# A change to a kernel

A Trainium2 kernel in Tile. Each change is traced through the code before it is run; then its result is given, and at the end why.

## The inputs

From the reference program:

~~~python
D_MODEL = 1024
BATCH = 1
SEQ = 256
DEPTH = 2
EPS = 1e-6
A_HEADS = 8
A_DHEAD = 64
A_QK = A_HEADS * 2 * A_DHEAD
A_V = A_HEADS * 2 * A_DHEAD
Q_BLOCK = 128
M_HEADS = 8
M_DQK = 64
M_DV = 128
M_QK = M_HEADS * M_DQK
M_V = M_HEADS * M_DV
CONV_K = 4
CHUNK = 64
F_BIAS_OFFSET = 3.0
D_FF = 2816
FFN_SCALE = 0.5
SPLIT_SIZES = [A_QK, A_QK, A_V, M_QK, M_QK, M_V, M_V, M_HEADS, M_HEADS, 2 * D_MODEL]
SPLIT_IDX = [int(v) for v in np.cumsum(SPLIT_SIZES)[:-1]]
C_IN = int(sum(SPLIT_SIZES))
kernel_name = "hybrid_diffattn_mlstm_macaron"
_drawn_inputs = setup_inputs
def setup_inputs(seed: int = 0) -> dict:
    key = jax.random.key(seed)
    ks = iter(jax.random.split(key, 32))
    L = DEPTH
    def nrm(shape, scale):
        return scale * jax.random.normal(next(ks), shape, jnp.float32)
    def gain(shape):
        return 1.0 + nrm(shape, 0.05)
    return {
        "x": nrm((BATCH, SEQ, D_MODEL), 1.0),
        "ffn1_norm_pre": gain((L, D_MODEL)),
        "ffn1_w_gu": nrm((L, D_MODEL, 2 * D_FF), D_MODEL ** -0.5),
        "ffn1_w_down": nrm((L, D_FF, D_MODEL), D_FF ** -0.5),
        "ffn1_norm_post": gain((L, D_MODEL)),
        "mix_norm_pre": gain((L, D_MODEL)),
        "w_in": nrm((L, D_MODEL, C_IN), D_MODEL ** -0.5),
        "attn_lam_q1": nrm((L, A_DHEAD), 0.1),
        "attn_lam_k1": nrm((L, A_DHEAD), 0.1),
        "attn_lam_q2": nrm((L, A_DHEAD), 0.1),
        "attn_lam_k2": nrm((L, A_DHEAD), 0.1),
        "attn_norm_w": gain((L, 2 * A_DHEAD)),
        "conv_w": nrm((L, CONV_K, 2 * M_QK), CONV_K ** -0.5),
        "conv_b": nrm((L, 2 * M_QK), 0.02),
        "igate_b": nrm((L, M_HEADS), 0.1),
        "fgate_b": F_BIAS_OFFSET + nrm((L, M_HEADS), 0.5),
        "mlstm_norm_w": gain((L, M_HEADS, M_DV)),
        "w_proj_a": nrm((L, A_V, D_MODEL), A_V ** -0.5),
        "w_proj_m": nrm((L, M_V, D_MODEL), M_V ** -0.5),
        "gate_b": nrm((L, 2 * D_MODEL), 0.01),
        "w_out": nrm((L, D_MODEL, D_MODEL), D_MODEL ** -0.5),
        "mix_norm_post": gain((L, D_MODEL)),
        "ffn2_norm_pre": gain((L, D_MODEL)),
        "ffn2_w_gu": nrm((L, D_MODEL, 2 * D_FF), D_MODEL ** -0.5),
        "ffn2_w_down": nrm((L, D_FF, D_MODEL), D_FF ** -0.5),
        "ffn2_norm_post": gain((L, D_MODEL)),
    }
def setup_inputs(seed=0):
    import zlib
    import numpy as np
    out = dict(_drawn_inputs(seed))
    spreads = {}
    factors = {'attn_lam_q2': 3.45, 'conv_b': 3.218, 'igate_b': 64.0, 'gate_b': 8.0}
    for name, (base, spread) in spreads.items():
        noise = np.random.default_rng([zlib.crc32(name.encode()), seed]).standard_normal(out[name].shape)
        drawn = base * np.exp(spread * noise) if base else spread * noise
        out[name] = __import__('jax').numpy.asarray(drawn.astype(out[name].dtype))
    for name, factor in factors.items():
        out[name] = (out[name] * factor).astype(out[name].dtype)
    return out
~~~

## The kernel

This version passes the check below. Parts that the changes do not touch are left out, as marked.

~~~python
import heapq
import math
from contextlib import ExitStack
import concourse.bass as bass
import concourse.tile as tile
from concourse import mybir
from concourse.masks import make_identity
from concourse._compat import with_exitstack
F32 = mybir.dt.float32
F32R = mybir.dt.float32r
BF16 = mybir.dt.bfloat16
AF = mybir.ActivationFunctionType
ALU = mybir.AluOpType
AX = mybir.AxisListType
P = 128
D = 1024
KD = D // P
T = 2
FF = 2816
FC = 256
NCH = FF // FC
# ... lines 22 to 28 stand in the diff
TR_NS = 107
ATT_STEP0 = 7000
ATT_STEP1 = 5000
REC_STEP = 3500
# ... lines 33 to 74 stand in the diff
    def _push(self, wait, gen, task):
        heapq.heappush(self.heap, (self.now + wait, self.count, gen, task))
        self.count += 1
    def step(self):
        ready, _, gen, task = heapq.heappop(self.heap)
        self.now = max(self.now, ready)
        try:
            cost, wait = next(gen)
        except StopIteration:
            task[0] = True
            return
        self.now += cost
        self._push(wait, gen, task)
    def ran(self, n):
# ... lines 89 to 94 stand in the diff
@with_exitstack
def kernel_body(ctx: ExitStack, tc: tile.TileContext, I, out):
# ... lines 97 to 104 stand in the diff
    raw_pool = ctx.enter_context(tc.tile_pool(name="raw", bufs=RAW_BUFS))
    hi_pool = ctx.enter_context(tc.tile_pool(name="whi", bufs=W_BUFS))
    lo_pool = ctx.enter_context(tc.tile_pool(name="wlo", bufs=W_BUFS))
    w4 = ctx.enter_context(tc.tile_pool(name="w4", bufs=5))
    wb = ctx.enter_context(tc.tile_pool(name="wb", bufs=2))
    w2 = ctx.enter_context(tc.tile_pool(name="w2", bufs=4))
    w1 = ctx.enter_context(tc.tile_pool(name="w1", bufs=6))
    sm = ctx.enter_context(tc.tile_pool(name="sm", bufs=3))
    acc = ctx.enter_context(tc.tile_pool(name="acc", bufs=4, space=bass.MemoryType.PSUM))
    mm = ctx.enter_context(tc.tile_pool(name="mm", bufs=2, space=bass.MemoryType.PSUM))
    tr = ctx.enter_context(tc.tile_pool(name="tr", bufs=2, space=bass.MemoryType.PSUM))
# ... lines 116 to 121 stand in the diff
        for c in range(NCH):
            for kp in range(KD // 2):
                src = [(guv[:, 2 * kp + j, :, c * FC:(c + 1) * FC], (j,)) for j in range(2)]
                W.add((l, n, "gu", c, kp), src, (2, 2, FC))
            for k in range(2 * c - 2, 2 * c if c < NCH - 1 else 2 * NCH):
                if k >= 0:
                    W.add((l, n, "dn", k), [(dn[k * P:(k + 1) * P, :], ())], (D,))
    C0 = dict(q=0, k=1024, v=2048, mq=3072, mk=3584, mv=4096, mo=5120, gate=6144, gl=6160)
    CHUNKS = [("q", 0), ("k", 0), ("va", 0), ("vg", 0), ("q", 1), ("k", 1), ("v", 1), ("mq", 0), ("mk", 0),
              ("mv", 0), ("mv", 1), ("mo", 0), ("mo", 1)]
    GLC = [("gl", 0), ("gl", 1), ("gl", 2), ("gl", 3)]
    SHAPES = {"va": (4, 256), "vg": (3, 272)}
    def add_chunk(l, c):
        w = I["w_in"][l].rearrange("(k p) c -> p k c", p=P)
        nk, n = SHAPES.get(c[0], (2, 512))
# ... lines 137 to 160 left out
    first_row = const.tile([KD, P], F32, name="first_row")
    for hh in range(2):
# ... lines 163 to 168 left out
    ident = const.tile([P, P], F32, name="ident")
# ... lines 170 to 184 left out
    cols = const.tile([P, L * COLS], F32, name="cols")
    lamn = const.tile([P, L], F32, name="lamn")
    gbias = const.tile([P, L, 2 * H], F32, name="gbias")
    def small_operands():
        rows = sm.tile([L * COLS, P], F32, tag="rows", name="rows", bufs=1)
        lamv = w2.tile([P, L, 4, 64], F32, tag="w2", name="lamv")
# ... lines 191 to 201 left out
        pc = tr.tile([P, 512], F32, tag="tr", name="pcols")
        nc.tensor.transpose(out=pc[:, :L * COLS], in_=rows, identity=ident[:L * COLS, :L * COLS])
        nc.vector.tensor_copy(cols, pc[:, :L * COLS])
        for l in range(L):
# ... lines 206 to 209 left out
            prod = w1.tile([P, 2, 64], F32, tag="w1", name=f"prod{l}")
            lv = lamv[:, l].rearrange("p (a b) d -> p a b d", b=2)
            nc.vector.tensor_tensor(prod, lv[:, :, 0, :], lv[:, :, 1, :], op=ALU.mult)
            nc.vector.reduce_sum(dots, prod, axis=AX.X)
            ex = sm.tile([P, 2], F32, tag="dots", name=f"lamexp{l}", bufs=2)
            nc.gpsimd.tensor_tensor(ex, econst[:, 0:2], dots, op=ALU.pow)
            nc.vector.scalar_tensor_tensor(lamn[:, l:l + 1], ex[:, 1:2], -lam_init, ex[:, 0:1],
                                           op0=ALU.add, op1=ALU.subtract)
        yield 107, 0
    def row(ap, nm):
# ... lines 220 to 234 stand in the diff
    def transposes(src, g, nm):
        pt = tr.tile([P, 4, P], F32, tag="tr", name=f"{nm}p{g}")
        for j in range(4):
            k = 4 * g + j
# ... lines 239 to 248 stand in the diff
            junk = w2.tile([P, 512], BF16, tag="junk", name=f"{nm}_j{hh}", bufs=2)
            nc.scalar.activation(junk, src[:, 512 * hh:512 * hh + 512], AF.Square, scale=scale,
                                 accum_out=ss[:, hh:hh + 1])
        return ss
    def rsqrt(dst, ss, eps, nm):
        v = sm.tile([P, 1], F32, tag="rv", name=f"{nm}_v")
        nc.gpsimd.tensor_scalar(v, ss[:, 0:1], ss[:, 1:2], eps, op0=ALU.add, op1=ALU.add)
        nc.gpsimd.tensor_tensor(dst, v, nhalf[:, 0:1], op=ALU.pow)
    def inverse_rms(t, rt, nm):
        ss = squares(x[:, t, :], 1.0 / 32.0, nm, range(2))
        rsqrt(rt[:, t:t + 1], ss, EPS, nm)
    class Sublayer:
        def __init__(self, i, post, pre):
            self.post_row, self.pre_row = post, pre
            self.nm = f"s{i + 1}"
        def begin(self):
            self.post = self.pre = None
            if self.pre_row is not None:
                self.rt = sm.tile([P, T], F32, tag="rt", name=f"{self.nm}rt", bufs=2)
                self.xT, self.tasks = [None] * T, [None] * T
        def load(self):
            self.post = row(self.post_row, f"{self.nm}post")
            if self.pre_row is not None:
                self.pre = row(self.pre_row, f"{self.nm}pre")
        def prepare(self, t):
            if self.pre is not None:
                self.xp = w4.tile([P, D], F32, tag="w4", name=f"{self.nm}xp{t}")
                for hh in range(2):
                    s = slice(512 * hh, 512 * hh + 512)
                    nc.vector.tensor_tensor(self.xp[:, s], x[:, t, s], self.pre[:, s], op=ALU.mult)
            self.yw = w4.tile([P, D], F32, tag="w4", name=f"{self.nm}yw{t}")
            self.xw = w4.tile([P, D], F32, tag="w4", name=f"{self.nm}xw{t}") if self.pre is not None else None
# ... lines 281 to 288 left out
        def finish(self, t):
            r = sm.tile([P, 1], F32, tag="rr", name=f"{self.nm}r{t}")
            rsqrt(r, self.ss, 4.0 * EPS, f"{self.nm}y{t}")
            hs = [slice(512 * hh, 512 * hh + 512) for hh in range(2)]
            yw = self.yw
            def update(s):
                nc.vector.scalar_tensor_tensor(x[:, t, s], yw[:, s], r, x[:, t, s], op0=ALU.mult, op1=ALU.add)
            if self.pre is None:
                for s in hs:
# ... lines 298 to 321 stand in the diff
        for hh in halves:
            c = slice(512 * hh, 512 * hh + 512)
            mm3(y[hh], s, (w[0][:, c], w[1][:, c]), first, last)
    def dense_tail(ys, n, ks, operand, weights, prepare, half, finish):
        for t in range(T):
# ... lines 327 to 345 stand in the diff
                    flow.need(sub_in.tasks[t])
                xh, xl = sub_in.xT[t]
# ... lines 348 to 374 stand in the diff
                   lambda t, y, hh: so.half(t, y, hh, 1.0 / 16.0), so.finish)
    def mix(l, sub_in, so):
        cb = l * COLS
        rt = sub_in.rt
        rq = sm.tile([P, T], F32, tag="rq", name=f"rq{l}", bufs=2)
        rh = sm.tile([P, T], F32, tag="rh", name=f"rh{l}", bufs=2)
        def chunk(c, handle):
            nk, n = SHAPES.get(c[0], (2, 512))
            for t in range(T):
                if c == CHUNKS[0]:
                    flow.need(sub_in.tasks[t])
                    nc.vector.tensor_scalar_mul(rq[:, t:t + 1], rt[:, t:t + 1], 0.125)
                    nc.vector.tensor_scalar_mul(rh[:, t:t + 1], rt[:, t:t + 1], 0.5)
# ... lines 388 to 394 stand in the diff
            ys = [new_y(f"{n}{l}_{t}") for t in range(T)]
# ... lines 396 to 406 stand in the diff
        joins = {}
# ... lines 408 to 423 stand in the diff
        nMl = sm.tile([H, 384], F32R, tag="nMl", name=f"nMl{l}", bufs=1)
        gtok = sm.tile([P, T, H], F32, tag="gtok", name=f"gtok{l}", bufs=1)
        em = sm.tile([P, T, H], F32, tag="em", name=f"em{l}", bufs=1)
        def gates():
            def s16(nm):
                return sm.tile([P, T, H], F32, tag="s16", name=f"{nm}{l}", bufs=8)
            fg = gsb[:, :, H:]
# ... lines 431 to 457 stand in the diff
                nc.vector.tensor_scalar_mul(nMh[:, dst], M[:, src], -1.0)
                nc.vector.scalar_tensor_tensor(nMl[:, dst], M[:, src], -1.0, nMh[:, dst].bitcast(F32),
# ... lines 460 to 476 stand in the diff
                nc.scalar.activation(dst, ps[:, 0:256], AF.Copy, scale=rt[:, t:t + 1])
                if half:
                    nc.vector.scalar_tensor_tensor(gsb[:, t, :], ps[:, 256:272], rt[:, t:t + 1], gbias[:, l, :],
                                                   op0=ALU.mult, op1=ALU.add)
            return handle
        def v1(t, ps):
# ... lines 483 to 494 stand in the diff
            joins[key] = joins.get(key, 0) + 1
            if joins[key] == n:
                tasks[key] = flow.spawn(then, wait)
        def attend(h, o):
            g, hh = divmod(h, 4)
# ... lines 500 to 524 stand in the diff
            nc.vector.scalar_tensor_tensor(ratio, sums[:, :, 0], lamn[:, l:l + 1], rec[:, :, 1],
                                           op0=ALU.mult, op1=ALU.mult)
            a = w1.tile([P, 3, P], F32, tag="w1", name=f"a{nm}")
            nc.vector.scalar_tensor_tensor(a[:, 0, :], p0[:, 1, :], ratio[:, 0:1], p0[:, 0, :],
# ... lines 529 to 559 stand in the diff
                for jp in range(2):
                    pt = tr.tile([P, 2, T * P], F32, tag="tr", name=f"{c[0]}p{l}_{jp}")
                    for j in range(2):
                        for t in range(T):
# ... lines 564 to 569 stand in the diff
                    for j in range(2):
                        i = base + 2 * jp + j
                        w[j] = [cols[:, cb + 8 * n + i:cb + 8 * n + i + 1] for n in range(4)]
                        bias = cols[:, cb + 32 + i:cb + 33 + i]
# ... lines 574 to 593 stand in the diff
            nc.gpsimd.memset(mv[g][:, :, :, P:], 1.0)
            def handle(t, ps):
                nc.scalar.activation(mv[g][:, t, :, 0:P], ps.rearrange("p (h d) -> p h d", h=4), AF.Copy,
                                     scale=rt[:, t:t + 1])
            return handle
        def recur(h):
            g, hh = divmod(h, 4)
            nm = f"{l}_{h}"
            A, S = (acc.tile([P, 512], F32, tag="acc", name=f"{n}{nm}") for n in ("zA", "zS"))
            nc.tensor.matmul(A[:, 0:384], lhsT=sel[0][:, h:h + 1].broadcast_to([H, P]), rhs=nMh, start=True, stop=False)
            nc.tensor.matmul(A[:, 0:384], lhsT=sel[0][:, h:h + 1].broadcast_to([H, P]), rhs=nMl, start=False, stop=True)
            r = slice(64 * (h % 2), 64 * (h % 2) + 64)
# ... lines 606 to 625 stand in the diff
            rc = sm.tile([P, T], F32, tag="rc", name=f"rc{nm}")
            nc.vector.reciprocal(rc, dn)
            if g not in hm:
                hm[g] = bt(f"hm{l}_{g}").rearrange("p (t h v) -> p t h v", t=T, h=4)
# ... lines 630 to 653 stand in the diff
                nc.scalar.activation(mo[g][:, t].rearrange("p h d -> p (h d)"), ps, AF.Tanh, scale=rh[:, t:t + 1])
                if t == 1:
                    join(("ym", g), 2, gated(g), 1000)
            return handle
        def spread(first, heads, start, step):
            for i, h in enumerate(heads):
                flow.spawn(first(h), start + step * i)
# ... lines 661 to 697 left out
        def to_ma(t, y, hh):
            s = slice(512 * hh, 512 * hh + 512)
            nc.scalar.copy(ma[t][:, s], y)
        def ma_tile(t):
            ma[t] = bt(f"ma{l}_{t}")
        dense_tail(*proj("w_proj_a", lambda t, k: tuple(z[:, t, k % 4, :] for z in yaT[k // 4]), [(), ()]),
# ... lines 704 to 719 stand in the diff
            if i < 2:
# ... lines 721 to 726 stand in the diff
        def merge(t, y, hh):
            s = slice(512 * hh, 512 * hh + 512)
            nc.vector.scalar_tensor_tensor(u[t][:, s], gm[t][:, s], 1.0, y, op0=ALU.add, op1=ALU.mult)
            nc.vector.tensor_tensor(u[t][:, s], u[t][:, s], ma[t][:, s], op=ALU.add)
        def merge_done(t):
            mT[t] = new_xT(t, f"mT{l}")
# ... lines 733 to 741 left out
    for i, (l, n) in enumerate(order):
        after = order[i + 1] if i + 1 < len(order) else None
        subs.append(Sublayer(i, I[norms[n][1]][l], I[norms[after[1]][0]][after[0]] if after else None))
    sub = Sublayer(-1, None, I["ffn1_norm_pre"][0])
# ... lines 746 to 766 stand in the diff
        so.begin()
        if n == 1:
            mix(l, sub, so)
        else:
            ffn(l, 1 if n == 0 else 2, sub, so)
        sub = so
# ... lines 773 to 795 left out
~~~

## The check

Each version is built for the chip and then run in the instruction-level simulator with its race detector on. The run must end, and the outputs must be finite and agree with the reference within bounds. A version can fail by a data race, a semaphore race, a deadlock, NaN or inf, wrong values, a read of memory that it has not written, or a refusal by the build. The simulator fills memory that was never written with NaN and refuses most reads of bytes that still belong to an earlier tile. Tile gives a tile its slot at its first write; tiles of one tag take their slots in the order in which the code first writes them, while other ready work may be reordered; a deadlock over slots is found when the kernel is built. The race detector takes semaphore waits and drains, with what follows from them, as order. Queue order serves between TensorE's matmuls and transposes, except in the row-tile case below; on another engine it does not order a compute instruction's write after an earlier compute instruction's read, whatever the distance. It also counts as data races, when nothing orders them, two engines on one PSUM bank and 32-partition quadrant, reads included; two matmuls from different row tiles of one tiling mode into one bank and quadrant; and two Pool instructions in which different Q7 cores both read or both write the same 16 partitions, the cores being counted from each operand's start partition. A wait on an engine's compute instruction covers its earlier compute instructions. Most reads of SBUF or PSUM bytes last written under another tensor's name are refused, padding included.

## Change 1, to the kernel above

~~~diff
--- before.py
+++ after.py
@@ -22,7 +22,7 @@
 H = 8
 EPS = 1e-6
 NEG = -1e30
-AHEAD = 4
+PACE = 1500
 RAW_BUFS = 5
 W_BUFS = 8
 MM_NS = 216
@@ -33,42 +33,60 @@
 COLS = 49
 class WeightStream:
     def __init__(self, nc, raw, hi, lo):
-        self.nc, self.raw, self.hi, self.lo = nc, raw, hi, lo
-        self.specs, self.index, self.done, self.next = [], {}, {}, 0
+        self.nc, self.raw_pool, self.hi, self.lo = nc, raw, hi, lo
+        self.specs, self.index, self.left, self.raws, self.done = [], {}, [], {}, {}
+        self.loaded = self.split = self.retired = 0
+        self.last = 0
     def add(self, key, src, dims):
         self.index[key] = len(self.specs)
         self.specs.append((src, dims))
-    def _emit(self, i):
+        self.left.append(T * math.prod(dims))
+    def _view(self, tile, dims):
+        names = "abc"[: len(dims)]
+        flat = tile[:, :math.prod(dims)]
+        return flat.rearrange(f"p ({' '.join(names)}) -> p {' '.join(names)}", **dict(zip(names, dims)))
+    def load_to(self, n):
+        while self.loaded < min(n, len(self.specs)):
+            i = self.loaded
+            src, dims = self.specs[i]
+            self.raws[i] = self.raw_pool.tile([P, D], F32, tag="raw", name=f"raw{i}")
+            dst = self._view(self.raws[i], dims)
+            for s, part in src:
+                self.nc.sync.dma_start(out=dst[(slice(None),) + part], in_=s)
+            self.loaded += 1
+    def split_to(self, n):
         nc = self.nc
-        src, dims = self.specs[i]
-        n = math.prod(dims)
-        names = "abc"[: len(dims)]
-        pat = f"p ({' '.join(names)}) -> p {' '.join(names)}"
-        sizes = dict(zip(names, dims))
-        raw = self.raw.tile([P, D], F32, tag="raw", name=f"raw{i}")
-        for s, part in src:
-            dst = raw[:, :n].rearrange(pat, **sizes)
-            nc.sync.dma_start(out=dst[(slice(None),) + part], in_=s)
-        hi = self.hi.tile([P, D], F32R, tag="whi", name=f"whi{i}")
-        lo = self.lo.tile([P, D], F32R, tag="wlo", name=f"wlo{i}")
-        step = n // 2 if i < 2 else n
-        for at in range(0, n, step):
-            c = slice(at, at + step)
-            nc.scalar.copy(hi[:, c], raw[:, c])
-            nc.vector.tensor_tensor(lo[:, c], raw[:, c], hi[:, c].bitcast(F32), op=ALU.subtract)
-        self.done[i] = (hi[:, :n].rearrange(pat, **sizes), lo[:, :n].rearrange(pat, **sizes))
-    def load_to(self, n):
-        while self.next < min(n, len(self.specs)):
-            self._emit(self.next)
-            self.next += 1
-    def get(self, key):
+        while self.split < min(n, len(self.specs)):
+            i = self.split
+            dims = self.specs[i][1]
+            m = math.prod(dims)
+            self.load_to(i + 1)
+            raw = self.raws.pop(i)
+            hi = self.hi.tile([P, D], F32R, tag="whi", name=f"whi{i}")
+            lo = self.lo.tile([P, D], F32R, tag="wlo", name=f"wlo{i}")
+            step = m // 2 if i < 2 else m
+            for at in range(0, m, step):
+                c = slice(at, at + step)
+                nc.scalar.copy(hi[:, c], raw[:, c])
+                nc.vector.tensor_tensor(lo[:, c], raw[:, c], hi[:, c].bitcast(F32), op=ALU.subtract)
+            self.done[i] = (self._view(hi, dims), self._view(lo, dims))
+            self.split += 1
+            self.load_to(self.split + RAW_BUFS)
+    def tick(self, now):
+        while self.retired < len(self.left) and self.left[self.retired] <= 0:
+            self.retired += 1
+        if now >= self.last + PACE and self.split < self.retired + W_BUFS:
+            self.split_to(self.split + 1)
+            self.last = now
+    def get(self, key, used):
         i = self.index[key]
-        self.load_to(i + AHEAD + 1)
+        self.split_to(i + 1)
+        self.left[i] -= used
         return self.done[i]
 class Flow:
-    def __init__(self):
-        self.now, self.heap, self.count = 0, [], 0
-    def spawn(self, gen, wait):
+    def __init__(self, weights):
+        self.now, self.heap, self.count, self.weights = 0, [], 0, weights
+    def spawn(self, gen, wait=0):
         task = [False]
         self._push(wait, gen, task)
         return task
@@ -89,6 +107,7 @@
         self.now += MM_NS * n
         while self.heap and self.heap[0][0] <= self.now:
             self.step()
+        self.weights.tick(self.now)
     def need(self, *tasks):
         while not all(t[0] for t in tasks):
             self.step()
@@ -97,8 +116,7 @@
     nc = tc.nc
     x_in = I["x"]
     L = I["w_in"].shape[0]
-    ctx.enter_context(tc.manual_schedule(engines={mybir.EngineType.PE}))
-    flow = Flow()
+    ctx.enter_context(tc.manual_schedule(engines={mybir.EngineType.PE, mybir.EngineType.Activation, mybir.EngineType.DVE}))
     const = ctx.enter_context(tc.tile_pool(name="const", bufs=1))
     big = ctx.enter_context(tc.tile_pool(name="big", bufs=13))
     xtp = ctx.enter_context(tc.tile_pool(name="xtp", bufs=1))
@@ -116,6 +134,7 @@
     def bt(nm, dt=F32, n=D):
         return big.tile([P, n], dt, tag="big", name=nm)
     W = WeightStream(nc, raw_pool, hi_pool, lo_pool)
+    flow = Flow(W)
     def add_ffn(l, n):
         gu, dn = I[f"ffn{n}_w_gu"][l], I[f"ffn{n}_w_down"][l]
         guv = gu.rearrange("(k p) (g f) -> p k g f", p=P, g=2)
@@ -220,15 +239,18 @@
         b = wb.tile([P, D], F32, tag="wb", name=nm)
         nc.sync.dma_start(out=b, in_=ap.partition_broadcast(P))
         return b
-    def split_out(dst_h, dst_l, src):
+    def split_out(dst_h, dst_l, src, ns):
         nc.scalar.copy(dst_h, src)
+        yield 0, 250 + ns
         nc.vector.tensor_tensor(dst_l, src, dst_h.bitcast(F32), op=ALU.subtract)
     def columns_split_out(dst_h, dst_l, src, w, nm):
         s = w2.tile([P, 4, P], F32, tag="w2", name=nm)
         nc.vector.tensor_tensor(s, src, w.unsqueeze(2).broadcast_to([P, 4, P]), op=ALU.mult)
-        split_out(dst_h, dst_l, s)
+        yield 0, 800
+        yield from split_out(dst_h, dst_l, s, 480)
     def scaled_split_out(dst_h, dst_l, src, w):
         nc.scalar.activation(dst_h, src, AF.Copy, scale=w)
+        yield 0, 800
         nc.vector.scalar_tensor_tensor(dst_l, src, w, dst_h.bitcast(F32), op0=ALU.mult, op1=ALU.subtract)
     def new_xT(t, nm):
         return tuple(xtp.tile([P, KD, P], F32R, tag=f"xT{p}{t}", name=f"{nm}{p}{t}") for p in "hl")
@@ -239,10 +261,15 @@
             nc.tensor.transpose(out=pt[:, j, :], in_=src[:, k * P:(k + 1) * P], identity=ident)
         return pt
     def transposed(src, xT, nm):
+        pts = []
         for g in range(2):
-            pt = transposes(src, g, nm)
-            split_out(xT[0][:, 4 * g:4 * g + 4, :], xT[1][:, 4 * g:4 * g + 4, :], pt)
-            yield 4 * TR_NS, 1200
+            pts.append(transposes(src, g, nm))
+            yield 4 * TR_NS, 200
+            nc.scalar.copy(xT[0][:, 4 * g:4 * g + 4, :], pts[g])
+        for g in range(2):
+            yield 0, 400
+            hi = xT[0][:, 4 * g:4 * g + 4, :]
+            nc.vector.tensor_tensor(xT[1][:, 4 * g:4 * g + 4, :], pts[g], hi.bitcast(F32), op=ALU.subtract)
     def squares(src, scale, nm, halves):
         ss = sm.tile([P, 2], F32, tag="ss", name=f"{nm}_ss")
         for hh in halves:
@@ -298,24 +325,30 @@
                     update(s)
                     nc.sync.dma_start(out=out[0, t * P:(t + 1) * P, s], in_=x[:, t, s])
                 return
-            for s in hs:
-                nc.vector.scalar_tensor_tensor(self.xw[:, s], self.xw[:, s], r, self.xp[:, s],
-                                               op0=ALU.mult, op1=ALU.add)
-            xw, xT = self.xw, new_xT(t, f"{self.nm}xT")
+            xw, xp, xT = self.xw, self.xp, new_xT(t, f"{self.nm}xT")
             def task():
+                yield 0, 1600
+                for s in hs:
+                    nc.vector.scalar_tensor_tensor(xw[:, s], xw[:, s], r, xp[:, s], op0=ALU.mult, op1=ALU.add)
+                yield 0, 900
                 yield from transposed(xw, xT, f"{self.nm}xT{t}")
+            def rest():
                 for s in hs:
                     update(s)
+                    yield 0, 900
                 inverse_rms(t, self.rt, f"{self.nm}n{t}")
             self.xT[t] = xT
-            self.tasks[t] = flow.spawn(task(), 2700)
+            self.tasks[t] = flow.spawn(task())
+            flow.spawn(rest(), 6500)
     def mm3(ps, s, w, first, last):
         sh, sl = s
         wh, wl = w
         nc.tensor.matmul(ps, lhsT=sh, rhs=wh, start=first, stop=False)
+        flow.ran(1)
         nc.tensor.matmul(ps, lhsT=sh, rhs=wl, start=False, stop=False)
+        flow.ran(1)
         nc.tensor.matmul(ps, lhsT=sl, rhs=wh, start=False, stop=last)
-        flow.ran(3)
+        flow.ran(1)
     def new_y(nm):
         return [acc.tile([P, 512], F32, tag="acc", name=f"{nm}_{hh}") for hh in range(2)]
     def dense(y, s, w, first, last, halves=(0, 1)):
@@ -327,19 +360,25 @@
             prepare(t)
             for hh in range(2):
                 for k in ks:
-                    dense(ys[t], operand(t, k), weights(k), k == 0, k == n - 1, (hh,))
+                    dense(ys[t], operand(t, k), weights(k, 512), k == 0, k == n - 1, (hh,))
                 half(t, ys[t][hh], hh)
             finish(t)
     def ffn(l, n, sub_in, so):
         ys = [new_y(f"y{l}{n}_{t}") for t in range(T)]
         hT = {}
         tasks = {}
-        def hidden(c, t, hh):
+        def hidden(c, t, ps, rt):
+            sg = w1.tile([P, FC], F32, tag="w1", name=f"sg{l}{n}_{c}_{t}")
+            nc.scalar.activation(sg, ps[:, 0:FC], AF.Silu, scale=rt)
+            yield 0, 600
+            hh = w1.tile([P, FC], F32, tag="w1", name=f"hh{l}{n}_{c}_{t}")
+            nc.vector.scalar_tensor_tensor(hh, ps[:, FC:], rt, sg, op0=ALU.mult, op1=ALU.mult)
+            yield 0, 900
             pt = tr.tile([P, 2, P], F32, tag="tr", name=f"hp{l}{n}_{c}_{t}")
             for j in range(2):
                 nc.tensor.transpose(out=pt[:, j, :], in_=hh[:, j * P:(j + 1) * P], identity=ident)
-            split_out(hT[c][0][:, t], hT[c][1][:, t], pt)
-            yield 2 * TR_NS, 0
+            yield 2 * TR_NS, 200
+            yield from split_out(hT[c][0][:, t], hT[c][1][:, t], pt, 264)
         def gu(c):
             for t in range(T):
                 if c == 0:
@@ -348,27 +387,23 @@
                 rt = sub_in.rt[:, t:t + 1]
                 ps = mm.tile([P, 512], F32, tag="mm", name=f"gu{l}{n}_{c}_{t}")
                 for k in range(KD):
-                    w = [p[:, k % 2].rearrange("p g f -> p (g f)") for p in W.get((l, n, "gu", c, k // 2))]
+                    w = [p[:, k % 2].rearrange("p g f -> p (g f)") for p in W.get((l, n, "gu", c, k // 2), 2 * FC)]
                     mm3(ps, (xh[:, k, :], xl[:, k, :]), w, k == 0, k == KD - 1)
                 if t == 0:
                     hT[c] = [big.tile([P, T, 2, P], F32R, tag="big", name=f"hT{p}{l}{n}_{c}") for p in "hl"]
-                sg = w1.tile([P, FC], F32, tag="w1", name=f"sg{l}{n}_{c}_{t}")
-                nc.scalar.activation(sg, ps[:, 0:FC], AF.Silu, scale=rt)
-                hh = w1.tile([P, FC], F32, tag="w1", name=f"hh{l}{n}_{c}_{t}")
-                nc.vector.scalar_tensor_tensor(hh, ps[:, FC:], rt, sg, op0=ALU.mult, op1=ALU.mult)
-                tasks[c, t] = flow.spawn(hidden(c, t, hh), 2500)
+                tasks[c, t] = flow.spawn(hidden(c, t, ps, rt))
         def operand(t, k):
             c, j = divmod(k, 2)
             flow.need(tasks[c, t])
             return hT[c][0][:, t, j, :], hT[c][1][:, t, j, :]
-        def weights(k):
-            return W.get((l, n, "dn", k))
+        def weights(k, used):
+            return W.get((l, n, "dn", k), used)
         for c in range(NCH):
             gu(c)
             if 1 <= c < NCH - 1:
                 for k in (2 * c - 2, 2 * c - 1):
                     for t in range(T):
-                        dense(ys[t], operand(t, k), weights(k), k == 0, False)
+                        dense(ys[t], operand(t, k), weights(k, D), k == 0, False)
             if c == 0:
                 so.load()
         dense_tail(ys, 2 * NCH, range(2 * NCH - 4, 2 * NCH), operand, weights, so.prepare,
@@ -388,7 +423,7 @@
                 xh, xl = sub_in.xT[t]
                 ps = mm.tile([P, 512], F32, tag="mm", name=f"in{l}_{c[0]}{c[1]}_{t}")
                 for k in range(KD):
-                    w = [p[:, k % nk] for p in W.get((l, "in", c, k // nk))]
+                    w = [p[:, k % nk] for p in W.get((l, "in", c, k // nk), n)]
                     mm3(ps[:, :n], (xh[:, k, :], xl[:, k, :]), w, k == 0, k == KD - 1)
                 handle(t, ps)
         def proj(n, sT, tasks):
@@ -396,11 +431,11 @@
             def operand(t, k):
                 flow.need(*tasks[t])
                 return sT(t, k)
-            def weights(k):
-                return W.get((l, n, k))
+            def weights(k, used):
+                return W.get((l, n, k), used)
             for t in range(T):
                 for k in range(KD // 2):
-                    dense(ys[t], operand(t, k), weights(k), k == 0, False)
+                    dense(ys[t], operand(t, k), weights(k, D), k == 0, False)
             return ys, KD, range(KD // 2, KD), operand, weights
         qT, kT, v, qk, mv, hm, mo, sel = ({} for _ in range(8))
         yaT, ymT = {}, {}
@@ -408,16 +443,17 @@
         tasks = {}
         def to_T(dst, scale, g, nm):
             dst[g] = bt(f"{nm}T{l}_{g}").rearrange("p (h q) -> p h q", h=4)
-            def turn(t, s):
+            def turn(t, ps):
+                s = w2.tile([P, 512], F32, tag="w2", name=f"{nm}{l}_{g}_{t}")
+                nc.scalar.activation(s, ps, AF.Copy, scale=scale[:, t:t + 1])
+                yield 0, 1100
                 pt = tr.tile([P, 4, P], F32, tag="tr", name=f"{nm}p{l}_{g}_{t}")
                 for j in range(4):
                     nc.tensor.transpose(out=pt[:, j, :], in_=s[:, j * P:(j + 1) * P], identity=ident)
+                yield 4 * TR_NS, 200
                 nc.vector.tensor_copy(dst[g][:, :, t * P:(t + 1) * P], pt)
-                yield 4 * TR_NS, 600
             def handle(t, ps):
-                s = w2.tile([P, 512], F32, tag="w2", name=f"{nm}{l}_{g}_{t}")
-                nc.scalar.activation(s, ps, AF.Copy, scale=scale[:, t:t + 1])
-                tasks[nm, g, t] = flow.spawn(turn(t, s), 2500)
+                tasks[nm, g, t] = flow.spawn(turn(t, ps))
             return handle
         gsb = sm.tile([P, T, 2 * H], F32, tag="gsb", name=f"gsb{l}", bufs=1)
         nMh = sm.tile([H, 384], F32R, tag="nMh", name=f"nMh{l}", bufs=1)
@@ -431,27 +467,33 @@
             na, e, d, s, s2, a, b, lf = (s16(n) for n in ("na", "ge", "gd", "gs", "gs2", "ga", "gb", "glf"))
             nc.vector.scalar_tensor_tensor(na, fg, -1.0, fg, op0=ALU.mult, op1=ALU.min)
             nc.gpsimd.tensor_tensor(e, econst.rearrange("p (t h) -> p t h", t=T), na, op=ALU.pow)
+            yield 0, 3500
             nc.vector.tensor_scalar_add(d, e, 2.0)
             nc.vector.reciprocal(d, d)
             nc.vector.tensor_tensor(s, e, d, op=ALU.mult)
+            yield 0, 300
             nc.vector.tensor_tensor(s2, s, s, op=ALU.mult)
             nc.vector.tensor_scalar_mul(a, s2, 1.0 / 15.0)
             for n in (13, 11, 9, 7, 5, 3):
+                yield 0, 300
                 nc.vector.scalar_tensor_tensor(b, a, 1.0 / n, s2, op0=ALU.add, op1=ALU.mult)
                 a, b = b, a
             nc.vector.scalar_tensor_tensor(b, a, 1.0, s, op0=ALU.add, op1=ALU.mult)
             nc.vector.tensor_scalar_min(na, fg, 0.0)
             nc.vector.scalar_tensor_tensor(lf, b, -2.0, na, op0=ALU.mult, op1=ALU.add)
-            yield 0, 12000
+            yield 0, 600
             gp = tr.tile([P, 512], F32, tag="tr", name=f"gp{l}")
             for t in range(T):
                 nc.tensor.transpose(out=gp[0:H, t * P:(t + 1) * P], in_=gsb[:, t, 0:H], identity=ident)
                 nc.tensor.transpose(out=gp[0:H, 256 + t * P:256 + (t + 1) * P], in_=lf[:, t, :], identity=ident)
             gT = w2.tile([H, 512], F32, tag="w2", name=f"gT{l}")
             F, g, M, m = (w1.tile([H, 256], F32, tag="w1", name=f"{n}{l}") for n in ("Fc", "gg", "Mx", "mt"))
+            yield 4 * TR_NS, 200
             nc.vector.tensor_copy(gT, gp[0:H, :])
+            yield 0, 800
             nc.vector.tensor_tensor_scan(F, ones_h, gT[:, 256:], 0.0, op0=ALU.mult, op1=ALU.add)
             nc.vector.tensor_tensor(g, gT[:, 0:256], F, op=ALU.subtract)
+            yield 0, 600
             nc.vector.tensor_tensor_scan(M, g, g, 0.0, op0=ALU.max, op1=ALU.max)
             nc.vector.tensor_tensor(m, F, M, op=ALU.add)
             for dst, src in ((slice(0, 256), slice(0, 256)), (slice(256, 384), slice(128, 256))):
@@ -460,17 +502,18 @@
                                                op0=ALU.mult, op1=ALU.subtract)
             sel[0] = sm.tile([H, H], F32R, tag="sel", name=f"sel{l}", bufs=1)
             nc.vector.tensor_copy(sel[0], ident[0:H, 0:H])
-            yield 4 * TR_NS, 6000
+            yield 0, 1500
             gp2 = tr.tile([P, 512], F32, tag="tr", name=f"gp2{l}")
             for t in range(T):
                 nc.tensor.transpose(out=gp2[:, t * H:(t + 1) * H], in_=g[:, t * P:(t + 1) * P],
                                     identity=ident[:H, :H])
                 nc.tensor.transpose(out=gp2[:, 16 + t * H:16 + (t + 1) * H], in_=m[:, t * P:(t + 1) * P],
                                     identity=ident[:H, :H])
+            yield 4 * TR_NS, 200
             nc.vector.tensor_copy(gtok.rearrange("p t h -> p (t h)"), gp2[:, 0:16])
             nc.scalar.activation(em.rearrange("p t h -> p (t h)"), gp2[:, 16:32], AF.Exp, scale=-1.0)
+            yield 0, 400
             nc.vector.tensor_scalar_mul(em, em, 32.0)
-            yield 4 * TR_NS, 1000
         def v0(half):
             def handle(t, ps):
                 dst = v[0][:, t, 2 * half:2 * half + 2, :].rearrange("p h d -> p (h d)")
@@ -483,12 +526,15 @@
             nc.scalar.activation(v[1][:, t].rearrange("p h d -> p (h d)"), ps, AF.Copy, scale=rt[:, t:t + 1])
         def group_norm(src, g, mul, eps, nm):
             sq = w4.tile([P, T, 4, P], F32, tag="w4", name=f"{nm}sq{l}_{g}")
+            yield 0, 200
             nc.scalar.activation(sq, src, AF.Square)
+            yield 0, 1200
             ss = sm.tile([P, 8], F32, tag="ss8", name=f"{nm}ss{l}_{g}")
             nc.vector.reduce_sum(ss, sq.rearrange("p t h v -> p (t h) v"), axis=AX.X)
             nc.vector.tensor_scalar(ss, ss, mul, eps, op0=ALU.mult, op1=ALU.add)
             r = sm.tile([P, 8], F32, tag="rr8", name=f"{nm}r{l}_{g}")
             nc.gpsimd.tensor_tensor(r, ss, nhalf[:, :8], op=ALU.pow)
+            yield 0, 3400
             nc.vector.tensor_tensor(src, src, r.rearrange("p (t h) -> p t h", t=T).unsqueeze(3).broadcast_to([P, T, 4, P]),
                                     op=ALU.mult)
         def join(key, n, then, wait):
@@ -500,25 +546,37 @@
             nm = f"{l}_{h}"
             q, k, va = qT[g], kT[g], v[g]
             S = [acc.tile([P, 512], F32, tag="acc", name=f"S{nm}_{mp}") for mp in range(2)]
-            for mp in range(2):
-                r = slice(64 * mp, 64 * mp + 64)
-                nc.tensor.matmul(S[mp][:, 0:2 * P], lhsT=q[r, hh, P:2 * P], rhs=k[r, hh, :], start=True, stop=True)
-                nc.tensor.matmul(S[mp][:, 2 * P:3 * P], lhsT=q[r, hh, 0:P], rhs=k[r, hh, 0:P], start=True, stop=True)
+            d1 = [S[mp][:, 0:2 * P] for mp in range(2)]
+            d0 = [S[mp][:, 2 * P:3 * P] for mp in range(2)]
             nmx = sm.tile([P, T, 2], F32, tag="nmx", name=f"nmx{nm}")
             p1 = w2.tile([P, 2, 2 * P], F32, tag="w2", name=f"p1{nm}")
             p0 = w1.tile([P, 2, P], F32, tag="w1", name=f"p0{nm}")
             sums = sm.tile([P, T, 2], F32, tag="sums", name=f"sums{nm}")
-            for mp in range(2):
-                d1 = S[mp][:, 0:2 * P]
-                d0 = S[mp][:, 2 * P:3 * P]
+            def scores(mp):
+                r = slice(64 * mp, 64 * mp + 64)
+                nc.tensor.matmul(S[mp][:, 0:2 * P], lhsT=q[r, hh, P:2 * P], rhs=k[r, hh, :], start=True, stop=True)
+                nc.tensor.matmul(S[mp][:, 2 * P:3 * P], lhsT=q[r, hh, 0:P], rhs=k[r, hh, 0:P], start=True, stop=True)
+            def maxima(mp):
                 dg = S[mp][:, P:3 * P].rearrange("p (b k) -> p b k", b=2)
                 nc.vector.tensor_tensor(dg, dg, qmask.unsqueeze(1).broadcast_to([P, 2, P]), op=ALU.add)
-                nc.vector.tensor_reduce(nmx[:, 1, mp:mp + 1], d1, axis=AX.X, op=ALU.max, negate=True)
-                nc.vector.tensor_reduce(nmx[:, 0, mp:mp + 1], d0, axis=AX.X, op=ALU.max, negate=True)
-                nc.scalar.activation(p1[:, mp, :], d1, AF.Exp, bias=nmx[:, 1, mp:mp + 1],
+                nc.vector.tensor_reduce(nmx[:, 1, mp:mp + 1], d1[mp], axis=AX.X, op=ALU.max, negate=True)
+                nc.vector.tensor_reduce(nmx[:, 0, mp:mp + 1], d0[mp], axis=AX.X, op=ALU.max, negate=True)
+            def exps(mp):
+                nc.scalar.activation(p1[:, mp, :], d1[mp], AF.Exp, bias=nmx[:, 1, mp:mp + 1],
                                      accum_out=sums[:, 1, mp:mp + 1])
-                nc.scalar.activation(p0[:, mp, :], d0, AF.Exp, bias=nmx[:, 0, mp:mp + 1],
+                nc.scalar.activation(p0[:, mp, :], d0[mp], AF.Exp, bias=nmx[:, 0, mp:mp + 1],
                                      accum_out=sums[:, 0, mp:mp + 1])
+            scores(0)
+            yield 640, 0
+            scores(1)
+            maxima(0)
+            yield 640, 200
+            maxima(1)
+            yield 0, 300
+            exps(0)
+            yield 0, 800
+            exps(1)
+            yield 0, 1000
             rec = sm.tile([P, T, 2], F32, tag="rec", name=f"rec{nm}")
             nc.vector.reciprocal(rec, sums)
             ratio = sm.tile([P, T], F32, tag="ratio", name=f"ratio{nm}")
@@ -529,31 +587,32 @@
                                            op0=ALU.mult, op1=ALU.add)
             nc.vector.scalar_tensor_tensor(a[:, 1:3, :].rearrange("p b k -> p (b k)"), p1[:, 1, :],
                                            ratio[:, 1:2], p1[:, 0, :], op0=ALU.mult, op1=ALU.add)
-            yield 1280, 7500
+            yield 0, 2000
             pt = tr.tile([P, 3, P], F32, tag="tr", name=f"apt{nm}")
             for j in range(3):
                 nc.tensor.transpose(out=pt[:, j, :], in_=a[:, j, :], identity=ident)
+            yield 3 * TR_NS, 200
             aT = w1.tile([P, 3, P], F32, tag="w1", name=f"aT{nm}")
             nc.scalar.copy(aT, pt)
-            yield 3 * TR_NS, 2600
+            yield 0, 900
             po = tr.tile([P, T, P], F32, tag="tr", name=f"po{nm}")
             nc.tensor.matmul(po[:, 0, :], lhsT=aT[:, 0, :], rhs=va[:, 0, hh, :], start=True, stop=True)
             nc.tensor.matmul(po[:, 1, :], lhsT=aT[:, 1, :], rhs=va[:, 0, hh, :], start=True, stop=False)
             nc.tensor.matmul(po[:, 1, :], lhsT=aT[:, 2, :], rhs=va[:, 1, hh, :], start=False, stop=True)
+            yield 640, 200
             nc.vector.tensor_tensor(o[:, :, hh, :], po, rec[:, :, 0:1].broadcast_to([P, T, P]), op=ALU.mult)
             join(("ya", g), 4, attended(g, o), 0)
-            yield 640, 0
         def attended(g, o):
-            group_norm(o, g, 1.0 / P, EPS, "on")
-            yield 0, 9000
+            yield from group_norm(o, g, 1.0 / P, EPS, "on")
+            yield 0, 1500
             yaT[g] = tuple(bt(f"ya{p}{l}_{g}", F32R).rearrange("p (t h q) -> p t h q", t=T, h=4) for p in "hl")
             for t in range(T):
                 pt = tr.tile([P, 4, P], F32, tag="tr", name=f"ypt{l}_{g}_{t}")
                 for j in range(4):
                     nc.tensor.transpose(out=pt[:, j, :], in_=o[:, t, j, :], identity=ident)
+                yield 4 * TR_NS, 200
                 yh, yl = (z[:, t].rearrange("p h q -> p (h q)") for z in yaT[g])
-                scaled_split_out(yh, yl, pt.rearrange("p h q -> p (h q)"), cols[:, cb + 40:cb + 41])
-                yield 4 * TR_NS, 0
+                yield from scaled_split_out(yh, yl, pt.rearrange("p h q -> p (h q)"), cols[:, cb + 40:cb + 41])
         def conv(c, base):
             s = w4.tile([P, T, 512], F32, tag="w4", name=f"{c[0]}{l}")
             def turn():
@@ -564,6 +623,7 @@
                             q = 2 * jp + j
                             nc.tensor.transpose(out=pt[:, j, t * P:(t + 1) * P], in_=s[:, t, q * P:(q + 1) * P],
                                                 identity=ident)
+                    yield 4 * TR_NS, 200
                     if base == 0:
                         qk[jp] = bt(f"qk{l}_{jp}").rearrange("p (i q) -> p i q", i=4)
                     ys, w = {}, {}
@@ -574,20 +634,23 @@
                         ys[j] = w1.tile([P, T * P], F32, tag="w1", name=f"cv{l}_{i}")
                         nc.scalar.activation(ys[j], pt[:, j, :], AF.Identity, scale=w[j][3], bias=bias)
                     for n in (2, 1, 0):
+                        yield 0, 800
                         for j in range(2):
                             o = 3 - n
                             nc.vector.scalar_tensor_tensor(ys[j][:, o:], pt[:, j, :T * P - o], w[j][n], ys[j][:, o:],
                                                            op0=ALU.mult, op1=ALU.add)
+                    yield 0, 1000
+                    th = w2.tile([P, 2, T * P], F32, tag="w2", name=f"ct{l}_{base}_{jp}")
                     for j in range(2):
-                        th = w1.tile([P, T * P], F32, tag="w1", name=f"ct{l}_{base}_{jp}{j}")
-                        nc.scalar.activation(th, ys[j], AF.Tanh, scale=0.5)
-                        nc.vector.scalar_tensor_tensor(qk[jp][:, base // 2 + j, :], th, 1.0, ys[j],
+                        nc.scalar.activation(th[:, j, :], ys[j], AF.Tanh, scale=0.5)
+                    yield 0, 700
+                    for j in range(2):
+                        nc.vector.scalar_tensor_tensor(qk[jp][:, base // 2 + j, :], th[:, j, :], 1.0, ys[j],
                                                        op0=ALU.add, op1=ALU.mult)
-                    yield 4 * TR_NS, 8000
             def handle(t, ps):
                 nc.scalar.activation(s[:, t, :], ps, AF.Copy, scale=rt[:, t:t + 1])
                 if t == 1:
-                    tasks[c[0]] = flow.spawn(turn(), 1500)
+                    tasks[c[0]] = flow.spawn(turn(), 1100)
             chunk(c, handle)
         def to_mv(g):
             mv[g] = bt(f"mv{l}_{g}", n=T * 4 * (P + 1)).rearrange("p (t h v) -> p t h v", t=T, h=4)
@@ -606,20 +669,24 @@
             qc, kc = qk[g][r, hh // 2, :], qk[g][r, 2 + hh // 2, :]
             nc.tensor.matmul(S[:, 0:256], lhsT=kc[:, 0:P], rhs=qc, start=True, stop=True)
             nc.tensor.matmul(S[:, 256:384], lhsT=kc[:, P:], rhs=qc[:, P:], start=True, stop=True)
+            yield 960, 200
             dg = A.rearrange("p (a b) -> p a b", a=2)[:, :, 0:P]
             nc.vector.tensor_tensor(dg, dg, smask.unsqueeze(1).broadcast_to([P, 2, P]), op=ALU.add)
+            yield 0, 500
             p = w1.tile([P, 384], F32, tag="w1", name=f"mp{nm}")
             nc.scalar.activation(p[:, 0:256], A[:, 0:256], AF.Exp, bias=gtok[:, 0, h:h + 1])
             nc.scalar.activation(p[:, 256:384], A[:, 256:384], AF.Exp, bias=gtok[:, 1, h:h + 1])
+            yield 0, 900
             ps = w1.tile([P, 384], F32, tag="w1", name=f"mps{nm}")
             nc.vector.tensor_tensor(ps, S[:, 0:384], p, op=ALU.mult)
-            yield 960, 4500
+            yield 0, 900
             m = mv[g]
             num = tr.tile([P, T, 256], F32, tag="tr", name=f"num{nm}")
             e = P + 1
             nc.tensor.matmul(num[:, 0, 0:e], lhsT=ps[:, 0:P], rhs=m[:, 0, hh, :], start=True, stop=True)
             nc.tensor.matmul(num[:, 1, 0:e], lhsT=ps[:, P:2 * P], rhs=m[:, 0, hh, :], start=True, stop=False)
             nc.tensor.matmul(num[:, 1, 0:e], lhsT=ps[:, 2 * P:], rhs=m[:, 1, hh, :], start=False, stop=True)
+            yield 640, 200
             dn = sm.tile([P, T], F32, tag="dn", name=f"dn{nm}")
             nc.vector.tensor_tensor(dn, num[:, :, P], em[:, :, h], op=ALU.max)
             nc.vector.scalar_tensor_tensor(dn, num[:, :, P], -1.0, dn, op0=ALU.mult, op1=ALU.max)
@@ -630,24 +697,22 @@
             nc.vector.tensor_tensor(hm[g][:, :, hh, :], num[:, :, 0:P], rc.unsqueeze(2).broadcast_to([P, T, P]),
                                     op=ALU.mult)
             join(("hm", g), 4, normed(g), 0)
-            yield 640, 0
         def normed(g):
-            group_norm(hm[g], g, 4.0 / P, 4.0 * EPS, "hn")
-            join(("ym", g), 2, gated(g), 5000)
-            yield 0, 0
+            yield from group_norm(hm[g], g, 4.0 / P, 4.0 * EPS, "hn")
+            join(("ym", g), 2, gated(g), 200)
         def gated(g):
             hs = hm[g].rearrange("p t h v -> p t (h v)")
             ms = mo[g].rearrange("p t h v -> p t (h v)")
             nc.vector.scalar_tensor_tensor(hs, ms, 1.0, hs, op0=ALU.add, op1=ALU.mult)
-            yield 0, 3500
+            yield 0, 1500
             ymT[g] = tuple(bt(f"ym{p}{l}_{g}", F32R).rearrange("p (t h q) -> p t h q", t=T, h=4) for p in "hl")
             for t in range(T):
                 pt = tr.tile([P, 4, P], F32, tag="tr", name=f"mpt{l}_{g}_{t}")
                 for j in range(4):
                     nc.tensor.transpose(out=pt[:, j, :], in_=hm[g][:, t, j, :], identity=ident)
+                yield 4 * TR_NS, 200
                 c = cb + 41 + 4 * g
-                columns_split_out(ymT[g][0][:, t], ymT[g][1][:, t], pt, cols[:, c:c + 4], f"yms{l}_{g}_{t}")
-                yield 4 * TR_NS, 0
+                yield from columns_split_out(ymT[g][0][:, t], ymT[g][1][:, t], pt, cols[:, c:c + 4], f"yms{l}_{g}_{t}")
         def to_mo(g):
             mo[g] = bt(f"mo{l}_{g}").rearrange("p (t h v) -> p t h v", t=T, h=4)
             def handle(t, ps):
@@ -704,16 +769,20 @@
                    ma_tile, to_ma, lambda t: None)
         def to_gate(i):
             s = slice(512 * (i % 2), 512 * (i % 2) + 512)
-            def handle(t, ps):
+            def gate(t, ps):
                 z = w2.tile([P, 512], F32, tag="w2", name=f"gz{l}_{i}_{t}")
                 nc.vector.scalar_tensor_tensor(z, ps, rt[:, t:t + 1], gb[i], op0=ALU.mult, op1=ALU.add)
+                yield 0, 1000
                 if i < 2:
                     nc.scalar.activation(z, z, AF.Tanh, scale=0.5)
+                    yield 0, 800
                     nc.vector.scalar_tensor_tensor(ma[t][:, s], z, 1.0, ma[t][:, s], op0=ALU.add, op1=ALU.mult)
                 else:
                     if i == 2:
                         gm[t] = bt(f"gm{l}_{t}")
                     nc.scalar.activation(gm[t][:, s], z, AF.Tanh, scale=0.5)
+            def handle(t, ps):
+                tasks["gate", i, t] = flow.spawn(gate(t, ps))
             return handle
         for i in range(4):
             chunk(("gl", i), to_gate(i))
@@ -721,6 +790,7 @@
                 gb.append(gate_row(i + 2))
         need_joined(("ym", 0))
         need_joined(("ym", 1))
+        flow.need(tasks["gate", 3, 0])
         mT, merged, u = [None] * T, [[None], [None]], {}
         def u_tile(t):
             u[t] = w4.tile([P, D], F32, tag="w4", name=f"mu{l}_{t}")
@@ -746,21 +816,27 @@
     sub.begin()
     first_cols = const.tile([P, KD], F32, name="first_cols")
     def first(t):
-        with tc.high_priority():
-            if t == 0:
-                pc = tr.tile([P, 512], F32, tag="tr", name="pfirst")
-                nc.tensor.transpose(out=pc[:, :KD], in_=first_row, identity=ident[:KD, :KD])
-                nc.vector.tensor_copy(first_cols, pc[:, :KD])
+        if t == 0:
+            pc = tr.tile([P, 512], F32, tag="tr", name="pfirst")
+            nc.tensor.transpose(out=pc[:, :KD], in_=first_row, identity=ident[:KD, :KD])
+            nc.vector.tensor_copy(first_cols, pc[:, :KD])
+        stages = []
+        for g in range(2):
+            pt = transposes(x[:, t, :], g, f"x0T{t}")
+            ks = slice(4 * g, 4 * g + 4)
+            yield 4 * TR_NS, 200 * t
+            stages.append(columns_split_out(sub.xT[t][0][:, ks, :], sub.xT[t][1][:, ks, :], pt, first_cols[:, ks],
+                                            f"x0s{t}{g}"))
+            yield next(stages[g])
+        for step in range(2):
             for g in range(2):
-                pt = transposes(x[:, t, :], g, f"x0T{t}")
-                ks = slice(4 * g, 4 * g + 4)
-                columns_split_out(sub.xT[t][0][:, ks, :], sub.xT[t][1][:, ks, :], pt, first_cols[:, ks], f"x0s{t}{g}")
+                yield next(stages[g], (0, 0))
         inverse_rms(t, sub.rt, f"n0{t}")
-        yield 8 * TR_NS, 0
     for t in range(T):
         sub.xT[t] = new_xT(t, "x0T")
         sub.tasks[t] = flow.spawn(first(t), 0 if t == 0 else 2600)
     flow.need(sub.tasks[0])
+    W.split_to(2)
     flow.spawn(small_operands(), 40000)
     for i, (l, n) in enumerate(order):
         so = subs[i]
~~~

### Trace

1. Hunks in order.
- Constants: `AHEAD` goes and `PACE` comes. WeightStream is split into `load_to`, `split_to`, `tick` and `get(key, used)` (tags raw 5, whi/wlo 8).
- Flow: takes `weights`, gives `spawn` a default wait, and `ran` now ends in `tick`.
- Body: the manual schedule now covers PE, Activation and DVE.
- `split_out`, `columns_split_out`, `scaled_split_out` become generators. `transposed` holds both `tr` tiles until the low parts.
- Sublayer `finish`: `task` loses the x update and `inverse_rms`, which move to `rest`, spawned at 6500.
- `mm3`: `ran(1)` after each matmul. `dense_tail`, `ffn`, `proj`: `used` counts. `hidden` takes `ps` and `rt`.
- mix: `to_T`, `gates`, `group_norm`, `attend`, `attended`, `conv`, `recur`, `normed`, `gated` and `to_gate` gain yields; `th` moves to tag w2.
- `first`: staged yields; `W.split_to(2)` follows it.

2. Weight counts. For gu, dims (2,2,256) give `left` 2*1024 = 2048; each get uses 512, two per t, two t: 2048. For dn, 1024 per t, or 512 per half in the tail, gives 2048. For va, 256*4*2 = 2048. For vg, dims (3,272) give 1632; the dims of its last piece are in lines left out, but an overcount would only stop early splits, since `get` forces `split_to(i + 1)`. The counts agree.

3. Does `get` retire too early? `self.left[i] -= used` runs before the matmuls are emitted. In `dense` with D, tile i retires at the `ran` after the first of six matmuls, and `tick` may emit the copy of tile i+8 into its slot. That ACT copy waits for the sixth matmul; nothing is overwritten, because release depends on all accessors. A cycle needs PE work emitted before that sixth matmul which depends on ACT or DVE work emitted after the tick. The span is four `ran(1)`, 864 ns. The printed data waits before PE work are 900 (`hidden`, `recur`, `attend`, `transposed` after xw), 1100 (`to_T`, `conv`) and 1500 or more, all longer. `gates` has 600, but it runs among chunks, where only one window of 216 ns exists. No data cycle appears here; `tr` slot collisions in mix remain possible, because the spawn times stand in lines left out.

4. `first`. `columns_split_out` yields 800, then `split_out` yields 730, then ends. One `next` emits the multiply, step 0 the copy, step 1 the subtraction, with `(0, 0)` as default. All three are emitted for both g before `inverse_rms`. This is complete, and `inverse_rms` stays inside the task that `flow.need(sub.tasks[0])` waits for at the first sublayer.

5. `finish` lost work from its task, so who waits for what moved? Before, `task` did the transposes, then `update(s)`, then `inverse_rms(t, self.rt, ...)`, so a finished `tasks[t]` meant that `rt[:, t]` had its write emitted. Now
`self.tasks[t] = flow.spawn(task())` covers only the xw update and the transposes, and
`flow.spawn(rest(), 6500)` returns a handle that nothing keeps.
`rest` emits the update for one half, yields 900, the other half, yields 900, then `inverse_rms`: the write of `rt[:, t]` comes about 8300 ns of model time after `finish(t)`.

6. Readers of `rt` in ffn: `hidden` uses `sub_in.rt[:, t:t + 1]`. `hidden(0, 0)` is spawned after 24 matmuls, 5184 ns after the sublayer begins. `finish(0)` is a further 24 tail matmuls earlier, so the write comes first (8300 < 10368). For t=1: two passes of 5184 give 10368 after `finish(1)`, again past 8300. Emission order holds in ffn.

7. Readers in mix. In `chunk`, for `c == CHUNKS[0]`:
`flow.need(sub_in.tasks[t])`
`nc.vector.tensor_scalar_mul(rq[:, t:t + 1], rt[:, t:t + 1], 0.125)`
and the same into `rh`. These stand before the matmuls of that t, not after. First mix: `order` feeds it from ffn1 of layer 0, whose `so` becomes `sub`.
- t=0: after `finish(0)`, the t=1 tail is 2 halves * 4 k * 3 matmuls * 216 = 5184, plus 2 * 428 for the two transpose groups of the task: about 6040. `finish(1)` and the start of mix follow. The task of t=0 ended near 4560 (1600 + 900 + 2056), so `need` returns at once. `rest(0)` is due at 6500, its `inverse_rms` at about 8300. The read at about 6040 is emitted first.
- t=1: the first chunk's t=0 pass takes 24 matmuls and the task's transposes, again about 6040 after `finish(1)`. `tasks[1]` is done by then, while `rest(1)` writes only at about 8300. This read precedes its write as well.

8. Could something close it? `need` steps the heap only while a task in its list is unfinished, and `rest` is in no list. Lines between the start of mix and the first chunk are partly left out; they would have to advance the model by over 2000 ns for t=0. For t=1 the gap between `need` and the read has no room for anything, and only the 24 matmuls and the heap's own steps lie before it. The order of tracing defines the dependency: a read with no earlier write gets none on the later one, and the later write becomes a write after a read. DVE, now under the manual schedule, keeps the two multiplies ahead of the work of `rest`.

9. What do those bytes hold? `self.rt` is a fresh `sm` tile of tag rt, two bufs, made in `begin`. Its only writer shown is `rsqrt(rt[:, t:t + 1], ss, EPS, nm)`. At the first mix the earlier rt tile is the first `sub`'s, so this one lies in the other slot, which is unwritten. The read is of bytes never written under that name.

10. Remaining places. w4 in the tail: xp0, yw0, xw0, xp1, yw1 make five, and xw1 is the sixth, written in the second tile's `half` near 2592, after `task` released xp0 and xw0 at 1600. No cycle. The row for `gate_row(i + 2)` is queued before `gate(i, 1)` reads `gb[i]`; that DMA merely waits for the reader emitted in the next `ran`. `flow.need(tasks["gate", 3, 0])` covers t=0, and t=1 runs during the following projection.

11. Weighing: a `tr` or slot cycle in mix is possible but not shown. The read of `rt` before `inverse_rms` is fixed by the emission order and met in the first layer's mix. The forecast is a read of never-written memory at `rq`; NaN further on would be the same fault seen later.

Verdict before the run: it reads memory that it has not written, or goes out of bounds (chance of passing: 4 in 100).

### Result

The version read memory that it had not written, or went out of bounds.

~~~text
RuntimeError: Attempt to read data for sbuf tensor s1rt_204 (id: 41) accessed memory that's uninitialized
~~~

## Trying a fix

Steps 5, 7 and 9 found this fault: `s1rt_204` is the `rt` tile of `Sublayer(0, ...)`, read in the first mix. The repair must keep the handle of `rest` and need it before each first reader; `hidden` rests on timing alone and gets the same guard.

~~~diff
--- before.py
+++ after.py
@@ -293,5 +293,5 @@
             if self.pre_row is not None:
                 self.rt = sm.tile([P, T], F32, tag="rt", name=f"{self.nm}rt", bufs=2)
-                self.xT, self.tasks = [None] * T, [None] * T
+                self.xT, self.tasks, self.norms = [None] * T, [None] * T, [None] * T
         def load(self):
             self.post = row(self.post_row, f"{self.nm}post")
@@ -340,5 +340,5 @@
             self.xT[t] = xT
             self.tasks[t] = flow.spawn(task())
-            flow.spawn(rest(), 6500)
+            self.norms[t] = flow.spawn(rest(), 6500)
     def mm3(ps, s, w, first, last):
         sh, sl = s
@@ -392,4 +392,6 @@
                 if t == 0:
                     hT[c] = [big.tile([P, T, 2, P], F32R, tag="big", name=f"hT{p}{l}{n}_{c}") for p in "hl"]
+                if c == 0:
+                    flow.need(sub_in.norms[t])
                 tasks[c, t] = flow.spawn(hidden(c, t, ps, rt))
         def operand(t, k):
@@ -419,6 +421,4 @@
                 if c == CHUNKS[0]:
                     flow.need(sub_in.tasks[t])
-                    nc.vector.tensor_scalar_mul(rq[:, t:t + 1], rt[:, t:t + 1], 0.125)
-                    nc.vector.tensor_scalar_mul(rh[:, t:t + 1], rt[:, t:t + 1], 0.5)
                 xh, xl = sub_in.xT[t]
                 ps = mm.tile([P, 512], F32, tag="mm", name=f"in{l}_{c[0]}{c[1]}_{t}")
@@ -426,4 +426,8 @@
                     w = [p[:, k % nk] for p in W.get((l, "in", c, k // nk), n)]
                     mm3(ps[:, :n], (xh[:, k, :], xl[:, k, :]), w, k == 0, k == KD - 1)
+                if c == CHUNKS[0]:
+                    flow.need(sub_in.norms[t])
+                    nc.vector.tensor_scalar_mul(rq[:, t:t + 1], rt[:, t:t + 1], 0.125)
+                    nc.vector.tensor_scalar_mul(rh[:, t:t + 1], rt[:, t:t + 1], 0.5)
                 handle(t, ps)
         def proj(n, sT, tasks):
@@ -837,4 +841,5 @@
         sub.tasks[t] = flow.spawn(first(t), 0 if t == 0 else 2600)
     flow.need(sub.tasks[0])
+    sub.norms = sub.tasks
     W.split_to(2)
     flow.spawn(small_operands(), 40000)
~~~

The multiplies now follow the matmuls of their `t` and a `need` on `rest`, so `rt[:, t]` is written first in the trace. By then the model time is past 8300, so `need` should step nothing and the PE order stays. The failing version reached the simulator, so its slots could be placed; only two small DVE instructions per `t` move. A later race or early read that the stop hid remains the main risk. Chance of passing: 80 in 100.

The patched version passed the check.

The run confirms that the early read of `rt` is gone; no chip ran it. The patch cures the fault: the multiplies are traced after `inverse_rms`, so Tile can order them. By the model times `need` finds `rest` finished. So "must keep the handle" in the try is too strong: by those times, moving the multiplies behind their matmuls would alone trace them after the write, and the `need` holds that order if the times change. It gives up the placing of the multiplies before their matmuls. The guard before `hidden` was not tested alone, so its need is unproven.

## Why change 1 failed

A tracked read gets a dependency on a write only if that write is traced before it; this comes from the emission order in the code and the refused read. Before the change `inverse_rms` ended `task` itself, so one `need` covered both the transposes and `rt`.

A chip would be harmed, though none was run: VectorE would read old SBUF bytes, and the `rq` and `rh` scales would be wrong.

The trace in hindsight. Steps 5, 7 and 9 decided it, and their numbers recount.

Step 3 is false in taking "The span is four `ran(1)`, 864 ns" as the whole model time: `step` also does `self.now += cost`, so one task costing 640 within the span makes it 1504, beyond the 900, 1100 and 1500 it was compared with.

Step 10 is false at "after `task` released xp0 and xw0 at 1600": only `xp0` has its last read there; `xw0` is read by transposes at about 2500 and 3128. One free slot still serves `xw1`.

Step 2's last vg piece and step 10's `gate_row` and `half` rest on left-out lines. The failing version already reached the simulator, so the slot cycle doubted in step 3 did not occur there; the patched version keeps the pacing and `tr` use, and passed.

To carry over. When a task is split so that part of its work is spawned separately, list each tile the moved part writes and check that every reader waits for the new task, or is otherwise traced after the write, rather than waiting only for the old task.
